# A change to a kernel

A Trainium2 kernel in raw Bass. Each change is traced through the code before it is run; then its result is given, and at the end why.

## The inputs

From the reference program:

~~~python
D_MODEL = 1024
BATCH = 1
SEQ = 256
DEPTH = 2
HEAD_DIM = 64
ROT_DIM = HEAD_DIM // 4
ROPE_THETA = 500000.0
NORM_EPS = 1e-6
NEG_INF = -1e30
MOBA_HEADS = 8
MOBA_BLOCK = 256
MOBA_TOPK = 3
MOBA_Q_CHUNK = 32
NSA_HEADS = 8
NSA_KV_HEADS = 2
NSA_GROUP = NSA_HEADS // NSA_KV_HEADS
NSA_CMP_LEN = 32
NSA_CMP_STRIDE = 16
NSA_CMP_HIDDEN = 256
NSA_SEL_BLOCK = 64
NSA_SEL_TOPK = 16
NSA_WINDOW = 512
NSA_Q_CHUNK = 32
NSA_FORCE = 1e4
DIFF_HEADS = 8
DIFF_QK_DIM = HEAD_DIM
DIFF_V_DIM = 2 * HEAD_DIM
DIFF_Q_CHUNK = 128
FFN_HIDDEN = -(-8 * D_MODEL // (3 * 256)) * 256
MOBA_W = MOBA_HEADS * HEAD_DIM
NSA_Q_W = NSA_HEADS * HEAD_DIM
NSA_KV_W = 3 * 2 * NSA_KV_HEADS * HEAD_DIM
NSA_GATE_W = 3 * NSA_HEADS
SPARSE_IN = 3 * MOBA_W + NSA_Q_W + NSA_KV_W + NSA_GATE_W
SPARSE_SPLITS = [MOBA_W, 2 * MOBA_W, 3 * MOBA_W, 3 * MOBA_W + NSA_Q_W, 3 * MOBA_W + NSA_Q_W + NSA_KV_W]
SPARSE_OUT = MOBA_W + NSA_Q_W
DIFF_OUT = DIFF_HEADS * DIFF_V_DIM
DEPTH_2 = 1
GRID_W = 64
EPS = 1e-6
def setup_inputs(seed=0):
    out = dict(first_inputs(seed))
    for name, value in second_inputs(seed + 1).items():
        if name != "x":
            out[name + "_2"] = value
    return out
def setup_inputs(seed=0):
    import zlib
    import numpy as np
    out = dict(_drawn_inputs(seed))
    spreads = {}
    factors = {'attn_norm': 3.66,
     'moba_q_norm': 8.0,
     'moba_k_norm': 8.0,
     'nsa_q_norm': 8.0,
     'nsa_k_norm': 8.0,
     'nsa_cmp_pos': 6.029,
     'diff_q_norm': 7.973,
     'diff_k_norm': 8.0,
     'diff_out_norm': 4.986,
     'ctx_2': 2.796,
     'c_ctx_2': 4.506,
     'ada_b_2': 3.192,
     'norm_g_2': 5.607,
     'dn_norm_g_2': 8.0,
     'final_g_2': 2.799}
    for name, (base, spread) in spreads.items():
        noise = np.random.default_rng([zlib.crc32(name.encode()), seed]).standard_normal(out[name].shape)
        drawn = base * np.exp(spread * noise) if base else spread * noise
        out[name] = jnp.asarray(drawn.astype(out[name].dtype))
    for name, factor in factors.items():
        out[name] = (out[name] * factor).astype(out[name].dtype)
    return out
~~~

## The kernel

This version passes the check below. Parts that the changes do not touch are left out, as marked.

~~~python
import math
from contextlib import ExitStack
import concourse.bass as bass
import numpy as np
from concourse import mybir
ALU = mybir.AluOpType
ACT = mybir.ActivationFunctionType
AX = mybir.AxisListType
F32 = mybir.dt.float32
F32R = mybir.dt.float32r
I32 = mybir.dt.int32
U32 = mybir.dt.uint32
P = 128
D = 1024
KT = D // P
S = 256
TT = S // P
EPS = 1e-6
NEG = -1e30
CW = 512
WIDE = CW // 2
AW = 2 * D
# ... lines 23 to 35 left out
DN_HEADS = 8
DN_CONV = 5
ROW = 64
NKEYS = 128
TOPK = 16
PHEADS = 8
EARLY = 64
SC = 384
class Stage:
    def __init__(self, nc, name):
        self.nc, self.name, self.stack, self.sems = nc, name, ExitStack(), []
# ... lines 47 to 50 left out
        for sem in self.sems:
# ... lines 52 to 55 left out
    def sb(self, name, shape, dtype=F32):
        return self.stack.enter_context(self.nc.sbuf_tensor(f"{self.name}_{name}", shape, dtype))
    def ps(self, name, shape):
        return self.stack.enter_context(self.nc.psum_tensor(f"{self.name}_{name}", shape, F32))
    def sem(self, name):
        self.sems.append(self.nc.alloc_semaphore(f"{self.name}_{name}"))
        return self.sems[-1]
# ... lines 63 to 67 left out
class InOrder:
    def __init__(self, engine, done):
        self.engine, self.done, self.n = engine, done, 0
# ... lines 71 to 74 left out
class Counted:
    def __init__(self, engine, done):
        self.engine, self.done, self.n = engine, done, 0
# ... lines 78 to 81 left out
    def wait(self, n):
        if n:
            self.engine.wait_ge(self.done, n)
def row_chunk(weights, chunk):
    n, c = divmod(chunk, KT)
# ... lines 87 to 98 stand in the diff
            for _, row, columns in self.vectors:
                if n * AW < columns:
                    yield row[:, n * AW:(n + 1) * AW], self.bias[n * AW:(n + 1) * AW]
    def zero(self, pool):
        for part, _ in self.parts():
            pool.memset(part, 0.0).then_inc(self.zeroed, 1)
    def load_bias(self, sp):
        for n, (part, bias) in enumerate(self.parts()):
            sp.wait_ge(self.zeroed, n + 1)
# ... lines 108 to 121 stand in the diff
            dve.wait_ge(self.bias_loaded, 16 * len(list(self.parts())))
        for silu_c, row, columns in self.vectors:
            if n * AW >= columns:
                continue
            acc = row[:, n * AW:(n + 1) * AW]
            last = dve.scalar_tensor_tensor(acc, w, silu_c[:, c:c + 1], acc, ALU.mult, ALU.add)
        last.then_inc(self.folded, 1)
class Sums:
    def __init__(self, nc, k, st, row, jobs, banks):
        self.k, self.row, self.jobs, self.banks = k, row, jobs, banks
        self.psum = st.ps("sum_psum", [P, banks, CW])
        self.summed, self.moved = (st.sem(n) for n in ("summed", "sum_moved"))
    def sum(self, pe):
        for n, j in enumerate(self.jobs):
            if n >= self.banks:
                pe.wait_ge(self.moved, n - self.banks + 1)
            pe.matmul(self.psum[:, n % self.banks, :], self.k["ones"][:], self.row[:, j * CW:(j + 1) * CW], start=True,
                      stop=True).then_inc(self.summed, 1)
    def move(self, act):
        for n, j in enumerate(self.jobs):
            act.wait_ge(self.summed, n + 1)
            act.copy(self.row[:, j * CW:(j + 1) * CW], self.psum[:, n % self.banks, :]).then_inc(self.moved, 1)
class Feed:
    def __init__(self, st, name, sources, slots):
        self.sources, self.slots, self.ring = sources, slots, len(slots)
        self.loaded = [st.sem(f"{name}_loaded{i}") for i in range(self.ring)]
    def slot(self, j):
        return self.slots[j % self.ring]
    def load(self, sp, j):
        to = self.slot(j)[:, 0:self.sources[j].shape[-1]]
        sp.dma_start(to, self.sources[j]).then_inc(self.loaded[j % self.ring], 16)
# ... lines 153 to 155 left out
    def wait(self, engine, j):
        engine.wait_ge(self.loaded[j % self.ring], 16 * (j // self.ring + 1))
def ring_slots(st, name, columns, ring=3):
    w = st.sb(name, [P, ring, columns])
    return [w[:, i, :] for i in range(ring)]
PIECES = 4
# ... lines 162 to 164 left out
        "incl": pst.sb("incl", [P, 2, P]),
# ... lines 166 to 171 left out
        "silu_c": pst.sb("silu_c", [P, 3, KT]),
# ... lines 173 to 182 left out
        ring = 4
# ... lines 184 to 187 left out
        vectors = st.ps("vectors", [P, 4, CW])
        psum = st.ps("psum", [P, 4, CW])
        slot_loaded = [st.sem(f"slot_loaded{i}") for i in range(ring)]
        pos_loaded, x_loaded, c_loaded, gains_loaded, b_loaded, filled, freq_set, reduced, tables, dve_done = (
            st.sem(n) for n in ("pos_loaded", "x_loaded", "c_loaded", "gains_loaded", "b_loaded", "filled",
                                "freq_set", "reduced", "tables", "dve_done"))
        c_ready, product, summed, squared, mean_ready, root_ready, h_ready, turned, hi_ready, copied = (
            st.sem(n) for n in ("c_ready", "product", "summed", "squared", "mean_ready", "root_ready", "h_ready",
                                "turned", "hi_ready", "copied"))
        source, bias = weights
        x = k["x"]
        silu_c = k["silu_c"][:, 0, :]
        groups = [(t, half) for t in range(TT) for half in range(2)]
        scale_first = (2, 3, 0, 1)
        block = st.block()
# ... lines 203 to 330 left out
                dve.tensor_tensor(target(k["h_lo"], n), turned_tile(n), target(k["h_hi"], n).bitcast(F32),
                                  ALU.subtract).then_inc(copied, 1)
# ... lines 333 to 357 left out
                act.copy(target(k["h_hi"], n), turned_tile(n)).then_inc(hi_ready, 1)
def normed(nc, k, name, x, g, shift, scale, out_t=None, row=None, loads=(), feeds=()):
# ... lines 360 to 364 left out
        squared, mean_ready, root_ready, h_ready, turned, copied, dve_done, hi_ready, extra = (
            st.sem(n) for n in ("squared", "mean_ready", "root_ready", "h_ready", "turned", "copied", "dve_done",
                                "hi_ready", "extra"))
        sums = Sums(nc, k, st, row[0], [row[1] + n for n in (2, 3, 0, 1)], 4) if row else None
        block = st.block()
# ... lines 370 to 376 left out
        def _(sp):
            for to, of in loads:
                sp.dma_start(to, of).then_inc(extra, 16)
            for feed in feeds:
                feed.begin(sp)
            if loads:
                sp.wait_ge(extra, 16 * len(loads))
# ... lines 384 to 391 left out
                act.copy(target(k["h_hi"] if out_t is None else out_t, n), turned_tile(n)).then_inc(hi_ready, 1)
# ... lines 393 to 407 left out
                dve.tensor_tensor(target(k["h_lo"], n), turned_tile(n), target(k["h_hi"], n).bitcast(F32),
                                  ALU.subtract).then_inc(copied, 1)
# ... lines 410 to 450 left out
def turn(nc, k, name, z, blocks, out_t, transfers=()):
    with Stage(nc, name) as st:
        banks = 6
        psum = st.ps("psum", [P, banks, CW])
        turned, copied = st.sem("turned"), st.sem("copied")
        moved = st.sem("moved")
        pairs = [blocks[i:i + 2] for i in range(0, len(blocks), 2)]
        block = st.block()
        @block.sync
        def _(sp):
            for to, of, arrived in transfers:
                sp.dma_start(to, of).then_inc(arrived, 16)
# ... lines 463 to 480 left out
        def _(dve):
            for n in range(0, len(pairs), 2):
                dve.wait_ge(turned, n + 1)
                dve.tensor_copy(*source(n)).then_inc(copied, 1)
        @block.scalar
        def _(act):
            for n in range(1, len(pairs), 2):
                act.wait_ge(turned, n + 1)
                act.copy(*source(n)).then_inc(moved, 1)
def project(nc, k, name, h_t, chunks, feed, residual=None, out=None, ada=None, row=None, loads=()):
    with Stage(nc, name) as st:
        beside = Modulation(nc, k, st, *ada) if ada else None
        sums = Sums(nc, k, st, row[0], row[1], 2) if row else None
        extra = st.sem("extra")
        halves = list(range(ada[2], ada[3])) if ada else []
        ring = feed.ring
        h_hi, h_lo = k["h_hi"], k["h_lo"]
        w_hi, w_lo = (st.sb(n, [P, 2, KT * WIDE], F32R) for n in ("w_hi", "w_lo"))
        tmp = st.sb("tmp", [P, 2, WIDE])
        psum = st.ps("psum", [P, 4, CW])
        h_hi_ready, h_split, w_hi_ready, w_split, product, taken, scaled, moved = (st.sem(n) for n in (
            "h_hi_ready", "h_split", "w_hi_ready", "w_split", "product", "taken", "scaled", "moved"))
        jobs = [(j, t) for j in range(len(chunks)) for t in range(TT)]
        block = st.block()
# ... lines 505 to 510 left out
        def low_w(engine, j):
            for p, cols in enumerate(parts(j)):
                engine.wait_ge(w_hi_ready, p + 1 if j == 0 else PIECES + j)
                engine.tensor_tensor(w_lo[:, j % 2, cols], feed.slot(j)[:, cols], w_hi[:, j % 2, cols].bitcast(F32),
                                     ALU.subtract).then_inc(w_split, 1)
                if j == 0 and h_t is not None:
                    low_h(engine, p)
# ... lines 518 to 538 left out
            def _(pool):
                beside.zero(pool)
# ... lines 541 to 610 left out
        beside = Modulation(nc, k, st, *ada)
        folds = list(range(ada[2], ada[3]))
        ring = feed.ring
        known = []
        for _, _, _, gain in groups:
            if not any(gain is g for g in known):
                known.append(gain)
        heads = [n // span for _, span, n, _ in groups for _ in range(span)]
        ends, at = {}, -1
        for group in groups:
# ... lines 621 to 624 left out
        h_hi, h_lo = k["h_hi"], k["h_lo"]
        w_hi, w_lo = (st.sb(n, [P, 2, KT * WIDE], F32R) for n in ("w_hi", "w_lo"))
        sq = st.sb("sq", [P, TT, most * HEAD])
# ... lines 628 to 630 left out
        banks = 8
        psum = st.ps("psum", [P, banks, CW])
        w_hi_ready, w_split, product, taken, moved, placed = (st.sem(n) for n in (
            "w_hi_ready", "w_split", "product", "taken", "moved", "placed"))
        gains_loaded, squared, summed, mean_ready, root_ready, factor_ready, rotated = (st.sem(n) for n in (
            "gains_loaded", "squared", "summed", "mean_ready", "root_ready", "factor_ready", "rotated"))
        jobs = [(j, t) for j in range(len(chunks)) for t in range(TT)]
        block = st.block()
# ... lines 639 to 661 left out
        def _(pool):
            beside.zero(pool)
# ... lines 664 to 683 left out
            def low_w(j):
                for p, cols in enumerate(parts(j)):
                    dve.wait_ge(w_hi_ready, p + 1 if j == 0 else PIECES + j)
                    dve.tensor_tensor(w_lo[:, j % 2, cols], feed.slot(j)[:, cols], w_hi[:, j % 2, cols].bitcast(F32),
                                      ALU.subtract).then_inc(w_split, 1)
# ... lines 689 to 743 left out
            def high_w(j):
                feed.wait(act, j)
                if j >= 2:
                    act.wait_ge(product, TT * (j - 1))
                for cols in parts(j):
                    act.copy(w_hi[:, j % 2, cols], feed.slot(j)[:, cols]).then_inc(w_hi_ready, 1)
# ... lines 750 to 791 left out
        beside = Modulation(nc, k, st, *ada)
# ... lines 793 to 812 left out
        block = st.block()
# ... lines 814 to 823 left out
        def _(pool):
            beside.zero(pool)
# ... lines 826 to 882 left out
            def fold(first, last):
                for n in range(first, last):
                    beside.fold(dve, halves[n])
# ... lines 886 to 931 left out
    pairs = []
# ... lines 933 to 939 left out
        ring = 3
# ... lines 941 to 944 left out
        ps = st.ps("ps", [P, 2, 2, CW])
        pp = st.ps("pp", [P, 2, CW])
        po = st.ps("po", [P, 2, CW])
        scored, masked, neg_max, exped, probs, turned, pt_ready, attended, stored, dve_done = (
            st.sem(n) for n in ("scored", "masked", "neg_max", "exped", "probs", "turned", "pt_ready",
                                "attended", "stored", "dve_done"))
        block = st.block()
        parts = ((0, P), (P, SC))
# ... lines 953 to 955 left out
        def _(sp):
            for feed in feeds:
                feed.begin(sp)
# ... lines 959 to 1067 left out
    ring = 3
# ... lines 1069 to 1073 left out
        py = st.ps("py", [P, TT * 2, CW])
# ... lines 1075 to 1077 left out
        gate, spare = feed_v.slot(n_tiles - 3), feed_v.slot(n_tiles - 2)
        tmp = spare.rearrange("p (a n) -> p a n", a=2)
        block = st.block()
# ... lines 1081 to 1164 left out
def chunked(source, width, first=0):
    return [(source[j], first + j * WIDE, WIDE) for j in range(width // WIDE)]
def fed(st, chunks, slots=None):
    return Feed(st, "in", [source for source, _, _ in chunks], slots or ring_slots(st, "w", KT * WIDE))
# ... lines 1169 to 1179 left out
                h_t = sb.sb("h_t", [P, KT, S])
# ... lines 1181 to 1222 left out
def feed_forward(nc, k, ins, layer, m, g, ada, row=None, loads=(), gate_row=None):
    with Stage(nc, f"ffnw{layer}") as sf:
        columns, rows = ins[f"ffn_columns{layer}"], ins[f"ffn_rows{layer}"]
        feeds = (Feed(sf, "u", [columns[i] for i in range(FFN_CHUNKS)], ring_slots(sf, "u", 2 * D)),
                 Feed(sf, "v", [rows[i] for i in range(FFN_CHUNKS)], ring_slots(sf, "v", D)))
# ... lines 1228 to 1273 left out
        def _(pool):
            beside.zero(pool)
# ... lines 1276 to 1397 left out
            def _(pe):
                made.sum(pe)
# ... lines 1400 to 1402 left out
        def _(sp):
            sp.dma_start(g[:], gain.partition_broadcast(P)).then_inc(loaded, 16)
            for feed in feeds:
                feed.begin(sp)
        @block.scalar
        def _(act):
            if gate is not None:
                act.activation(gate, gate, ACT.Silu).then_inc(gated, 1)
            act.wait_ge(mean_ready, 1)
            act.activation(ss[:], ss[:], ACT.Sqrt).then_inc(root_ready, 1)
            if made:
                made.move(act)
# ... lines 1415 to 1555 left out
            def low_w(h):
                pool.wait_ge(w_hi_ready, h + 1)
                pool.tensor_tensor(w_lo[:, h % 2, :], w[:, h % ring, :], w_hi[:, h % 2, :].bitcast(F32), ALU.subtract
                                   ).then_inc(w_split, 1)
# ... lines 1560 to 1663 left out
            def high_w(h):
                act.wait_ge(w_loaded[h % ring], 16 * (h // ring + 1))
                if h >= 2:
                    act.wait_ge(multiplied, h - 1)
                act.copy(w_hi[:, h % 2, :], w[:, h % ring, :]).then_inc(w_hi_ready, 1)
# ... lines 1669 to 1703 left out
def delta_qkv(nc, k, ins, h_t, q_t, k_t, v_t, y, feed):
    with Stage(nc, "dnqkv") as st:
# ... lines 1706 to 1716 left out
        def _(sp):
            sp.dma_start(taps[:], ins["dn_conv"]).then_inc(taps_loaded, 16)
            for b in range(ring, blocks):
                sp.wait_ge(w_split, b - ring + 1)
                feed.load(sp, b)
        @block.gpsimd
        def _(pool):
            for b in range(blocks):
                pool.wait_ge(w_hi_ready, b + 1)
                pool.tensor_tensor(w_lo[:, b % 2, :], feed.slot(b), w_hi[:, b % 2, :].bitcast(F32), ALU.subtract
                                   ).then_inc(w_split, 1)
# ... lines 1728 to 1744 left out
        def _(dve):
# ... lines 1746 to 1752 left out
            for b in range(blocks):
# ... lines 1754 to 1758 left out
                for tap in (0, 1, 3, 4):
                    s = tap - mid
                    for lo, hi, row in ((0, S, ROW), (S, XC, S)):
# ... lines 1762 to 1764 left out
                        of = psum[:, b % 4, lo:hi].rearrange("p (r w) -> p r w", w=row)[
# ... lines 1766 to 1771 left out
        def _(act):
            def high_w(b):
                feed.wait(act, b)
                if b >= 2:
                    act.wait_ge(product, b - 1)
                act.copy(w_hi[:, b % 2, :], feed.slot(b)).then_inc(w_hi_ready, 1)
            high_w(0)
            for c in range(KT):
                act.copy(h_hi[:, c, :], h_t[:, c, :]).then_inc(h_hi_ready, 1)
            high_w(1)
            for b in range(blocks):
                kind, h = b // KT, b % KT
                n = S if b < KT else XC
                to = q_t[:, h, :] if kind == 0 else (k_t, v_t)[kind - 1][h // 4][:, h % 4, 0:n]
                if b + 2 < blocks:
# ... lines 1787 to 1806 stand in the diff
        len_q = st.sb("len_q", [P, TT, DH])
# ... lines 1808 to 1844 stand in the diff
                for h in range(DN_HEADS):
                    at = t * DN_HEADS + h
# ... lines 1847 to 1885 stand in the diff
            act.wait_ge(go_ready, 3)
            act.copy(parts[:, 0:TT, 2, 0, :], to_go[:, 0:TT, 2, :]).then_inc(hi_ready, 1)
            act.activation(k_scale[:], to_go[:, :, 1, :], ACT.Exp).then_inc(exps, 1)
            act.activation(q_scale[:], to_go[:, 0:TT, 2, :], ACT.Exp).then_inc(exps, 1)
# ... lines 1890 to 1907 stand in the diff
                of = e[:, :, lo:lo + DH]
                step(dve.tensor_scalar(of, v, -1.0, None, ALU.mult))
# ... lines 1910 to 1922 stand in the diff
                                     ALU.mult).then_inc(g_ready, 1)
            dve.wait_ge(norm_logged, 2)
            step(dve.tensor_tensor(low_b[:], low_b[:], e[:, :, 0:DH], ALU.subtract))
            for d in range(2):
                heads = slice(d * DN_HEADS, (d + 1) * DN_HEADS)
# ... lines 1928 to 1951 stand in the diff
    BANKS, RING = 4, 3
    with Stage(nc, "dnmat") as st:
        dt = st.sb("dt", [P, RING, 2, 2, P])
        pick = st.sb("pick", [P, DH])
        sel = st.sb("sel", [P, DH, P], F32R)
# ... lines 1957 to 1962 stand in the diff
        sel_made, sel_ready, mask_ready, grams, summed, decays, used = (
            st.sem(n) for n in ("sel_made", "sel_ready", "mask_ready", "grams", "summed", "decays", "used"))
        rows = dg["rows"]
# ... lines 1966 to 1971 stand in the diff
                pair, h0 = units[u]
                if u >= 2:
                    pe.wait_ge(used, done_by[u - 2])
                for n in range(2):
                    for m, t in enumerate((2 * pair, 2 * pair + 1)):
# ... lines 1977 to 1987 left out
            for j, (u, d, kind) in enumerate(jobs):
# ... lines 1989 to 1994 left out
                bank = pexp[:, j % BANKS, :]
# ... lines 1996 to 2006 left out
        def _(dve):
            dve.tensor_tensor(pick[:], k["ident"][:, 0:DH], k["ident"][:, DH:2 * DH], ALU.add).then_inc(sel_made, 1)
            dve.wait_ge(sel_made, 1)
            dve.tensor_copy(sel[:], pick[:].unsqueeze(2).broadcast_to([P, DH, P])).then_inc(sel_ready, 1)
            for j, (u, d, kind) in enumerate(jobs):
                pair, h0 = units[u]
                grid = (pgram if kind else pkq)[:, u % 2, :].rearrange("p (h t s) -> p h t s", h=2, t=2)
                to = (at_m if kind else qd)[:, 2 * pair:2 * pair + 2, d, h0:h0 + 2, :].rearrange("p t h s -> p h t s")
# ... lines 2015 to 2020 stand in the diff
            act.copy(masks[:, 0], k["decay_mask"][:]).then_inc(mask_ready, 1)
            act.copy(masks[:, 1], k["strict"][:]).then_inc(mask_ready, 1)
            act.wait_ge(sel_made, 1)
            act.activation(minus[:], pick[:].unsqueeze(2).broadcast_to([P, DH, P]), ACT.Copy, scale=-1.0
# ... lines 2025 to 2183 left out
def delta_recurrence(nc, k, dg, q_t, k_t, k_tok, v_tok, inv_t, qd, o):
# ... lines 2185 to 2188 left out
    with Stage(nc, "dnrec") as st:
# ... lines 2190 to 2323 left out
        def _(dve):
            done = Counted(dve, dve_done)
            def right_side(i):
# ... lines 2327 to 2330 left out
                scaled = done.at(dve.tensor_tensor(r, four(pks[:, i % 2, :]), factor("k_scale", i), ALU.mult))
# ... lines 2332 to 2334 left out
            def finish(i):
# ... lines 2336 to 2345 left out
                if t < TT:
# ... lines 2347 to 2349 left out
                    to, inner = four(o[:, t, cols]), four(poi[:, n % 2, :])
                    if any(job[0] == t and job[2] == g for job in jobs[:i]):
                        dve.wait_ge(out_done, n)
                        part = done.at(dve.tensor_tensor(to, to, inner, ALU.add))
                        done.wait(part)
                        inner = to
                    dve.tensor_tensor(to, inner, tmp[:, n % 2], ALU.add).then_inc(out_done, 1)
            for i in range(n_jobs + 2):
                if FIRST <= i < n_jobs:
# ... lines 2359 to 2365 stand in the diff
        turned, copied, moved = st.sem("turned"), st.sem("copied"), st.sem("moved")
        jobs = [(v_t, out, t, g) for v_t, out in pairs for t in range(TILES) for g in range(2)]
# ... lines 2368 to 2373 stand in the diff
        def _(pe):
            for n, (v_t, _, t, g) in enumerate(jobs):
                if n >= banks:
                    prior = n - banks
                    pe.wait_ge(copied if prior % 2 == 0 else moved, prior // 2 + 1)
# ... lines 2379 to 2383 left out
        def _(dve):
            for n in range(0, len(jobs), 2):
                _, out, t, g = jobs[n]
                dve.wait_ge(turned, n + 1)
                dve.tensor_copy(out[:, t, g * CW:(g + 1) * CW], psum[:, n % banks, :]).then_inc(copied, 1)
        @block.scalar
        def _(act):
            for n in range(1, len(jobs), 2):
                _, out, t, g = jobs[n]
                act.wait_ge(turned, n + 1)
                act.copy(out[:, t, g * CW:(g + 1) * CW], psum[:, n % banks, :]).then_inc(moved, 1)
def delta_layer(nc, k, ins, mod, modc, free):
    x = k["x"]
    m = [mod[:, i * D:(i + 1) * D] for i in range(6)]
    with Stage(nc, "dn") as st:
        o = modc[:].rearrange("p (t d) -> p t d", t=TT)
        gate = mod[:, 0:2 * D].rearrange("p (t d) -> p t d", t=TT)
        with Stage(nc, "dna") as sa:
            q_t = free[:, TILES * D:6 * D].rearrange("p (h s) -> p h s", h=DN_HEADS)
            k_t = sa.sb("k_t", [P, DN_HEADS, XC])
            k_halves = [k_t[:, 0:4, :], k_t[:, 4:8, :]]
            v_tok = sa.sb("v_tok", [P, TILES, D])
            dg = {n: sa.sb(n, [P, TILES, DH]) for n in ("beta", "k_scale", "exp_rest", "exp_last")}
            dg["q_scale"] = sa.sb("q_scale", [P, TT, DH])
            dg["rows"] = sa.sb("rows", [P, 2 * TILES + TT, P], F32R)
            with Stage(nc, "dnb") as sb:
                h_t = sb.sb("h_t", [P, KT, XC])
                feed = Feed(sb, "qkv", [ins["dn_w_qkv"][b] for b in range(3 * KT)],
                            [free[:, i * D:(i + 1) * D] for i in range(1, 4)])
                with Stage(nc, "dnc") as sc:
                    ctx = sc.sb("ctx", [P, TT, D])
                    g = free[:, 0:D]
                    normed(nc, k, "dnorm", x, g, m[0], m[1], h_t[:, :, 0:S], row=(mod, 0),
                           loads=[(ctx[:], ins["ctx"].rearrange("(t p) d -> p t d", p=P))])
                    normed(nc, k, "dcnorm", ctx, g, None, None, h_t[:, :, S:XC], row=(modc, 0), feeds=(feed,))
                v_t = [row.rearrange("p (h s) -> p h s", h=4) for row in (modc[:, 0:2 * D], mod[:, 0:2 * D])]
                delta_qkv(nc, k, ins, h_t, q_t, k_halves, v_t, v_tok[:, 0, :].rearrange("p (a n) -> p a n", a=2), feed)
# ... lines 2421 to 2434 stand in the diff
        chunks = chunked(ins["dn_w_out"], D)
        feed = fed(st, chunks)
        head_norm(nc, k, "dnon", o, ins["dn_norm_g"], 1.0, gate=gate, row=(mod, (4, 5, 10, 11)), feeds=(feed,))
        turn(nc, k, "dnot", o, [i * P for i in range(KT)], h_t)
        project(nc, k, "dnout", h_t, chunks, feed, residual=(x, m[2]),
                loads=[(m[0], ins["norm_g2"][1].partition_broadcast(P))], row=(mod, (6, 7, 8, 9)))
def peer_scores(nc, k, ins, scores, feed, copies):
    with Stage(nc, "pq") as st:
# ... lines 2443 to 2446 left out
        h_hi, h_lo = k["h_hi"], k["h_lo"]
        w_hi, w_lo = (st.sb(n, [P, 2, KT * WIDE], F32R) for n in ("w_hi", "w_lo"))
        q_t = st.sb("q_t", [P, 16, S])
# ... lines 2450 to 2452 left out
        keys_loaded, w_hi_ready, w_split, product, q_ready, scored, stored, copied = (
            st.sem(n) for n in ("keys_loaded", "w_hi_ready", "w_split", "product", "q_ready", "scored", "stored",
# ... lines 2455 to 2469 left out
        def _(dve):
            for j in range(n_chunks):
                for p, cols in enumerate(parts(j)):
                    dve.wait_ge(w_hi_ready, p + 1 if j == 0 else PIECES + j)
                    dve.tensor_tensor(w_lo[:, j % 2, cols], feed.slot(j)[:, cols], w_hi[:, j % 2, cols].bitcast(F32),
                                      ALU.subtract).then_inc(w_split, 1)
# ... lines 2476 to 2505 left out
            def high_w(j):
                feed.wait(act, j)
                if j >= 2:
                    act.wait_ge(product, per * (j - 1))
                for cols in parts(j):
                    act.copy(w_hi[:, j % 2, cols], feed.slot(j)[:, cols]).then_inc(w_hi_ready, 1)
# ... lines 2512 to 2563 left out
            def step(instruction):
                done.wait(done.at(instruction))
# ... lines 2566 to 2802 left out
        def _(sp):
            sp.dma_start(g, ins["final_g"].partition_broadcast(P)).then_inc(loaded, 16)
            for t in range(TT):
                sp.wait_ge(ready, t + 1)
                sp.dma_start(out[t * P:(t + 1) * P, :], x[:, t, :]).then_inc(stored, 16)
            sp.wait_ge(stored, 16 * TT)
        @block.scalar
        def _(act):
            for t in range(TT):
                act.activation(junk, x[:, t, :], ACT.Square, accum_out=ss[:, t:t + 1]).then_inc(squared, 1)
                act.wait_ge(squared, t + 1)
            act.wait_ge(mean_ready, 1)
            act.activation(ss[:], ss[:], ACT.Sqrt).then_inc(root_ready, 1)
# ... lines 2816 to 2922 left out
~~~

## The check

Each version is built for the chip and then run in the instruction-level simulator with its race detector on. The run must end, and the outputs must be finite and agree with the reference within bounds. A version can fail by a data race, a semaphore race, a deadlock, NaN or inf, wrong values, a read of memory that it has not written, or a refusal by the build. The simulator fills memory that was never written with NaN and refuses most reads of bytes that still belong to an earlier tile.

## Change 1, to the kernel above

~~~diff
--- before.py
+++ after.py
@@ -87,12 +87,15 @@
     tiles = AW // WIDE
     return weights[n * tiles:(n + 1) * tiles, :, c, :].rearrange("j p n -> p j n")
 class Modulation:
-    def __init__(self, nc, k, st, weights, vectors, first, last):
+    def __init__(self, nc, k, st, weights, vectors, first, last, slots=None):
         (self.weights, self.bias), self.vectors, self.first = weights, vectors, first
         self.starts = [n for n in range(3) if first <= n * KT < last]
         self.zeroed, self.bias_loaded = st.sem("ada_zeroed"), st.sem("ada_bias_loaded")
-        self.w = st.sb("ada_w", [P, 2, AW // WIDE, WIDE])
-        self.w_loaded = [st.sem(f"ada_w_loaded{i}") for i in range(2)]
+        if slots is None:
+            w = st.sb("ada_w", [P, 2, AW])
+            slots = [w[:, i, :] for i in range(2)]
+        self.slots = slots
+        self.w_loaded = [st.sem(f"ada_w_loaded{i}") for i in range(len(slots))]
         self.folded = st.sem("ada_folded")
     def parts(self):
         for n in self.starts:
@@ -108,14 +111,15 @@
             sp.dma_start(part[0:1, :], bias.unsqueeze(0)).then_inc(self.bias_loaded, 16)
     def load(self, sp, chunk):
         at = chunk - self.first
-        if at >= 2:
-            sp.wait_ge(self.folded, at - 1)
-        sp.dma_start(self.w[:, at % 2], row_chunk(self.weights, chunk)).then_inc(self.w_loaded[at % 2], 16)
+        if at >= len(self.slots):
+            sp.wait_ge(self.folded, at - len(self.slots) + 1)
+        to = self.slots[at % len(self.slots)].rearrange("p (j n) -> p j n", n=WIDE)
+        sp.dma_start(to, row_chunk(self.weights, chunk)).then_inc(self.w_loaded[at % len(self.slots)], 16)
     def fold(self, dve, chunk):
         at = chunk - self.first
         n, c = divmod(chunk, KT)
-        w = self.w[:, at % 2].rearrange("p j n -> p (j n)")
-        dve.wait_ge(self.w_loaded[at % 2], 16 * (at // 2) + 16)
+        w = self.slots[at % len(self.slots)]
+        dve.wait_ge(self.w_loaded[at % len(self.slots)], 16 * (at // len(self.slots)) + 16)
         if at and c:
             dve.wait_ge(self.folded, at)
         if c == 0:
@@ -1787,20 +1791,18 @@
                     high_w(b + 2)
                 act.wait_ge(conved, b + 1)
                 act.activation(to, y[:, b % 2, 0:n], ACT.Silu).then_inc(silued, 1)
-def delta_gates(nc, k, ins, h_t, q_t, k_tok, dg, ada):
+def delta_gates(nc, k, ins, h_t, q_t, k_tok, dg, small, chunks, feed, out, spare):
     beta, k_scale, q_scale, exp_rest, exp_last, rows = (dg[n] for n in (
         "beta", "k_scale", "q_scale", "exp_rest", "exp_last", "rows"))
+    w, dt, la, loaded = small
     wide = [P, TILES, DH]
+    h_hi, h_lo = k["h_hi"], k["h_lo"]
     with Stage(nc, "dngate") as st:
-        w = st.sb("w", [P, KT, 2 * DH])
-        dt = st.sb("dt", [P, DH])
-        la = st.sb("la", [P, DH])
         a = st.sb("a", wide)
         e = st.sb("e", [P, TILES, 2 * DH])
         low_b = st.sb("low_b", wide)
         eps = st.sb("eps", [P, 2])
-        square_q = st.sb("square_q", [P, DN_HEADS, S])
-        square_k = st.sb("square_k", [P, 2, D])
+        square_k = st.sb("square_k", [P, 2, CW])
         sum_k = st.sb("sum_k", [P, TILES, DN_HEADS])
         log_q = st.sb("log_q", [P, TT, DN_HEADS])
         len_k = st.sb("len_k", wide)
@@ -1808,37 +1810,76 @@
         to_go = st.sb("to_go", [P, TILES, 3, DH])
         parts = st.sb("parts", [P, TILES, 3, P // DH, DH], F32R)
         zero = st.sb("zero", [P, 1])
-        pba = st.ps("pba", [P, CW])
-        pq = st.ps("pq", [P, CW])
-        pg = st.ps("pg", [P, CW])
-        pl = st.ps("pl", [P, CW])
+        ba_t = st.sb("ba_t", [P, XC])
+        stack = st.sb("stack", [P, 2 * DH])
+        w_hi, w_lo = (st.sb(n, [P, 2, KT * WIDE], F32R) for n in ("w_hi", "w_lo"))
+        for_dve, for_act = st.ps("for_dve", [P, CW]), st.ps("for_act", [P, CW])
         pr = st.ps("pr", [P, 3, CW])
-        loaded, made, product, q_squared, q_summed, k_summed, neg_abs, exp_abs, one_plus, logged, norm_logged, g_ready, \
-            sums, zeroed, go_ready, hi_ready, parts_ready, turned, rest_ready, exps, dve_done = (st.sem(n) for n in (
-                "loaded", "made", "product", "q_squared", "q_summed", "k_summed", "neg_abs", "exp_abs", "one_plus",
-                "logged", "norm_logged", "g_ready", "sums", "zeroed", "go_ready", "hi_ready", "parts_ready", "turned",
-                "rest_ready", "exps", "dve_done"))
+        banks = 3
+        pgate = st.ps("pgate", [P, banks, CW])
+        pba, pg = for_dve[:, 0:TILES * 2 * DH], for_dve[:, TILES * 2 * DH:TILES * 3 * DH]
+        pq, pl = for_act[:, 0:TT * DN_HEADS], for_act[:, TT * DN_HEADS:TT * DN_HEADS + TILES * DH]
+        made, stack_made, ba_made, ba_moved, product, k_squared, q_squared, q_summed, k_summed, neg_abs, exp_abs, one_plus, \
+            logged, norm_logged, g_ready, sums, zeroed, go_ready, hi_ready, parts_ready, turned, rest_ready, exps, \
+            dve_done = (st.sem(n) for n in (
+                "made", "stack_made", "ba_made", "ba_moved", "product", "k_squared", "q_squared", "q_summed", "k_summed", "neg_abs",
+                "exp_abs", "one_plus", "logged", "norm_logged", "g_ready", "sums", "zeroed", "go_ready", "hi_ready",
+                "parts_ready", "turned", "rest_ready", "exps", "dve_done"))
+        h_hi_ready, h_split, w_hi_ready, w_split, projected, taken, moved = (st.sem(n) for n in (
+            "h_hi_ready", "h_split", "w_hi_ready", "w_split", "projected", "taken", "moved"))
         turns = [(t, v) for t in range(TILES) for v in range(3 if t < TT else 2)]
-        beside = Modulation(nc, k, st, *ada)
+        square_q = spare.rearrange("p (h s) -> p h s", h=DN_HEADS)
+        jobs = [(j, t) for j in range(len(chunks)) for t in range(TT)]
+        ring = feed.ring
         block = st.block()
+        def pieces(j):
+            n = KT * WIDE
+            step = n // PIECES if j == 0 else n
+            return [slice(at, at + step) for at in range(0, n, step)]
         @block.sync
         def _(sp):
-            sp.dma_start(w[:].rearrange("p c n -> p (c n)"), ins["dn_w_ba"]).then_inc(loaded, 16)
-            sp.dma_start(dt[:], ins["dn_dt_bias"].partition_broadcast(P)).then_inc(loaded, 16)
-            sp.dma_start(la[:], ins["dn_a_log"].partition_broadcast(P)).then_inc(loaded, 16)
-            for chunk in range(ada[2], ada[3]):
-                beside.load(sp, chunk)
+            for j in range(ring, len(chunks)):
+                sp.wait_ge(w_split, PIECES + j - ring)
+                feed.load(sp, j)
         @block.gpsimd
         def _(pool):
             pool.memset(eps[:, 0:1], EPS).then_inc(made, 1)
             pool.memset(eps[:, 1:2], EPS * P).then_inc(made, 1)
+            for n in range(2 * TILES):
+                of = k_tok[:, n // 2, n % 2 * CW:(n % 2 + 1) * CW]
+                if n >= 2:
+                    pool.wait_ge(k_summed, n - 1)
+                pool.tensor_tensor(square_k[:, n % 2], of, of, ALU.mult).then_inc(k_squared, 1)
         @block.tensor
         def _(pe):
+            def job(n):
+                j, t = jobs[n]
+                if j:
+                    pe.wait_ge(w_split, PIECES + j)
+                if n >= banks:
+                    prior = n - banks
+                    pe.wait_ge(taken if prior % 2 == 0 else moved, prior // 2 + 1)
+                bank = pgate[:, n % banks, 0:WIDE]
+                tokens = slice(t * P, (t + 1) * P)
+                for c in range(KT):
+                    if n == 0 and c % 2 == 0:
+                        pe.wait_ge(w_split, c // 2 + 1)
+                        pe.wait_ge(h_split, c // 2 + 1)
+                    cols = slice(c * WIDE, (c + 1) * WIDE)
+                    pe.matmul(bank, h_hi[:, c, tokens], w_hi[:, j % 2, cols], start=(c == 0), stop=False)
+                    pe.matmul(bank, h_hi[:, c, tokens], w_lo[:, j % 2, cols], start=False, stop=False)
+                    last = pe.matmul(bank, h_lo[:, c, tokens], w_hi[:, j % 2, cols], start=False, stop=(c == KT - 1))
+                last.then_inc(projected, 1)
             pe.wait_ge(loaded, 48)
+            for c in range(KT):
+                group = slice(c % 4 * 2 * DH, (c % 4 + 1) * 2 * DH)
+                last = pe.matmul(pr[group, 0, :], w[:, c, :], h_t[:, c, :], start=(c < 4), stop=(c >= KT - 4))
+            last.then_inc(ba_made, 1)
+            pe.wait_ge(stack_made, 1)
+            pe.wait_ge(ba_moved, 1)
             for t in range(TILES):
-                for c in range(KT):
-                    last = pe.matmul(pba[:, t * 2 * DH:(t + 1) * 2 * DH], h_t[:, c, t * P:(t + 1) * P], w[:, c, :],
-                                     start=(c == 0), stop=(c == KT - 1))
+                last = pe.matmul(pba[:, t * 2 * DH:(t + 1) * 2 * DH], ba_t[:, t * P:(t + 1) * P], stack[:], start=True,
+                                 stop=True)
             last.then_inc(product, 1)
             pe.wait_ge(q_squared, 1)
             for t in range(TT):
@@ -1847,39 +1888,62 @@
                     last = pe.matmul(pq[:, at:at + 1], square_q[:, h, t * P:(t + 1) * P], k["ones"][:, 0:1], start=True,
                                      stop=True)
             last.then_inc(q_summed, 1)
+            for n in range(2):
+                job(n)
             pe.wait_ge(g_ready, 1)
-            for t in range(TILES):
-                for d in range(2):
-                    at = t * DH + d * DN_HEADS
-                    pe.matmul(pg[:, at:at + DN_HEADS], k["incl"][:, d, :], a[:, t, d * DN_HEADS:(d + 1) * DN_HEADS],
-                              start=True, stop=True)
+            for d in range(2):
+                heads = slice(d * DN_HEADS, (d + 1) * DN_HEADS)
+                pe.matmul(pg.rearrange("p (t n) -> p t n", t=TILES)[:, :, heads], k["incl"][:, d, :], a[:, :, heads],
+                          start=True, stop=True)
             pe.matmul(pl[:, 0:TILES * DH], k["ones"][:], a[:].rearrange("p t n -> p (t n)"), start=True,
                       stop=True).then_inc(sums, 1)
+            for n in range(2, 5):
+                job(n)
             pe.wait_ge(parts_ready, 2)
             for n, (t, v) in enumerate(turns):
                 last = pe.transpose(pr[:, n // 4, n % 4 * P:(n % 4 + 1) * P],
                                     parts[:, t, v].rearrange("p a n -> p (a n)").bitcast(F32), k["ident"][:])
             last.then_inc(turned, 1)
+            for n in range(5, len(jobs)):
+                job(n)
         @block.scalar
         def _(act):
-            act.activation(square_q[:], q_t, ACT.Square).then_inc(q_squared, 1)
-            act.copy(zero[:], k["ident"][:, 0:1]).then_inc(zeroed, 1)
-            act.wait_ge(zeroed, 1)
-            act.activation(parts[:].rearrange("p t v a n -> p (t v a n)"), zero[:].broadcast_to([P, TILES * 3 * P]),
-                           ACT.Copy, scale=0.0).then_inc(zeroed, 1)
+            def high_w(j):
+                feed.wait(act, j)
+                if j >= 2:
+                    act.wait_ge(projected, TT * (j - 1))
+                for p, cols in enumerate(pieces(j)):
+                    act.copy(w_hi[:, j % 2, cols], feed.slot(j)[:, cols]).then_inc(w_hi_ready, 1)
+                    if j == 0:
+                        act.copy(h_hi[:, 2 * p:2 * p + 2, :], h_t[:, 2 * p:2 * p + 2, 0:S]).then_inc(h_hi_ready, 1)
+            def move(n):
+                j, t = jobs[n]
+                act.wait_ge(projected, n + 1)
+                act.copy(out[:, t, chunks[j][1]:chunks[j][1] + WIDE], pgate[:, n % banks, 0:WIDE]).then_inc(moved, 1)
+            act.activation(square_q, q_t, ACT.Square).then_inc(q_squared, 1)
+            high_w(0)
+            act.wait_ge(ba_made, 1)
+            act.copy(ba_t[:], pr[:, 0, :]).then_inc(ba_moved, 1)
+            high_w(1)
             act.wait_ge(loaded, 48)
             act.activation(la[:], la[:], ACT.Exp).then_inc(exp_abs, 1)
             act.wait_ge(neg_abs, 2)
             act.activation(beta[:], beta[:], ACT.Exp, scale=-1.0).then_inc(exp_abs, 1)
             act.activation(e[:], e[:], ACT.Exp).then_inc(exp_abs, 1)
+            act.wait_ge(one_plus, 1)
+            act.activation(e[:], e[:], ACT.Ln).then_inc(logged, 1)
             act.wait_ge(made, 2)
             act.wait_ge(q_summed, 1)
             act.activation(log_q[:].rearrange("p t h -> p (t h)"), pq[:, 0:TT * DN_HEADS], ACT.Ln, bias=eps[:, 1:2],
                            scale=float(P)).then_inc(norm_logged, 1)
-            act.wait_ge(k_summed, TILES)
+            act.wait_ge(k_summed, 2 * TILES)
             act.activation(sum_k[:], sum_k[:], ACT.Ln, bias=eps[:, 0:1]).then_inc(norm_logged, 1)
-            act.wait_ge(one_plus, 1)
-            act.activation(e[:], e[:], ACT.Ln).then_inc(logged, 1)
+            act.copy(zero[:], k["ident"][:, 0:1]).then_inc(zeroed, 1)
+            act.wait_ge(zeroed, 1)
+            act.activation(parts[:].rearrange("p t v a n -> p (t v a n)"), zero[:].broadcast_to([P, TILES * 3 * P]),
+                           ACT.Copy, scale=0.0).then_inc(zeroed, 1)
+            move(1)
+            high_w(2)
             act.wait_ge(zeroed, 2)
             act.wait_ge(go_ready, 2)
             act.copy(parts[:, :, 0:2, 0, :], to_go[:, :, 0:2, :]).then_inc(hi_ready, 1)
@@ -1890,18 +1954,38 @@
             act.wait_ge(rest_ready, 1)
             act.activation(exp_last[:].rearrange("p t n -> p (t n)"), pl[:, 0:TILES * DH], ACT.Exp).then_inc(exps, 1)
             act.activation(exp_rest[:], exp_rest[:], ACT.Exp).then_inc(exps, 1)
+            move(3)
+            high_w(3)
+            move(5)
+            move(7)
         @block.vector
         def _(dve):
             step = InOrder(dve, dve_done)
-            for t in range(TILES):
-                sq = square_k[:, t % 2]
-                step(dve.tensor_tensor(sq, k_tok[:, t], k_tok[:, t], ALU.mult))
-                dve.tensor_reduce(sum_k[:, t], sq.rearrange("p (h d) -> p h d", h=DN_HEADS), AX.X, ALU.add
-                                  ).then_inc(k_summed, 1)
-            for chunk in range(ada[2], ada[2] + 2):
-                beside.fold(dve, chunk)
+            def low_w(j):
+                for p, cols in enumerate(pieces(j)):
+                    dve.wait_ge(w_hi_ready, p + 1 if j == 0 else PIECES + j)
+                    dve.tensor_tensor(w_lo[:, j % 2, cols], feed.slot(j)[:, cols], w_hi[:, j % 2, cols].bitcast(F32),
+                                      ALU.subtract).then_inc(w_split, 1)
+                    if j == 0:
+                        dve.wait_ge(h_hi_ready, p + 1)
+                        dve.tensor_tensor(h_lo[:, 2 * p:2 * p + 2, :], h_t[:, 2 * p:2 * p + 2, 0:S],
+                                          h_hi[:, 2 * p:2 * p + 2, :].bitcast(F32), ALU.subtract).then_inc(h_split, 1)
+            def take(n):
+                j, t = jobs[n]
+                dve.wait_ge(projected, n + 1)
+                dve.tensor_copy(out[:, t, chunks[j][1]:chunks[j][1] + WIDE], pgate[:, n % banks, 0:WIDE]).then_inc(taken, 1)
+            def sum_of_squares(t):
+                for half in range(2):
+                    dve.wait_ge(k_squared, 2 * t + half + 1)
+                    dve.tensor_reduce(sum_k[:, t, 4 * half:4 * half + 4],
+                                      square_k[:, half].rearrange("p (h d) -> p h d", h=4), AX.X, ALU.add
+                                      ).then_inc(k_summed, 1)
+            dve.tensor_reduce(stack[:], k["ident"][:].rearrange("p (j n) -> p n j", n=2 * DH), AX.X, ALU.add
+                              ).then_inc(stack_made, 1)
+            low_w(0)
+            sum_of_squares(0)
             dve.wait_ge(product, 1)
-            ba = pba[:, 0:TILES * 2 * DH].rearrange("p (t n) -> p t n", t=TILES)
+            ba = pba.rearrange("p (t n) -> p t n", t=TILES)
             dve.tensor_copy(beta[:], ba[:, :, 0:DH]).then_inc(neg_abs, 1)
             step(dve.tensor_tensor(a[:], ba[:, :, DH:2 * DH], dt[:].unsqueeze(1).broadcast_to(wide), ALU.add))
             for lo, v in ((0, ba[:, :, 0:DH]), (DH, a[:])):
@@ -1910,13 +1994,15 @@
                 last = dve.tensor_tensor(of, of, v, ALU.min)
             last.then_inc(neg_abs, 1)
             step(dve.tensor_scalar(low_b[:], ba[:, :, 0:DH], 0.0, None, ALU.min))
+            sum_of_squares(1)
+            low_w(1)
             dve.wait_ge(exp_abs, 3)
             dve.tensor_scalar(e[:], e[:], 1.0, None, ALU.add).then_inc(one_plus, 1)
             step(dve.tensor_scalar(beta[:], beta[:], 1.0, None, ALU.add))
             step(dve.reciprocal(beta[:], beta[:]))
             step(dve.tensor_scalar(a[:], a[:], 0.0, None, ALU.max))
-            for chunk in range(ada[2] + 2, ada[3]):
-                beside.fold(dve, chunk)
+            sum_of_squares(2)
+            sum_of_squares(3)
             dve.wait_ge(logged, 1)
             step(dve.tensor_tensor(a[:], a[:], e[:, :, DH:2 * DH], ALU.add))
             dve.scalar_tensor_tensor(a[:], a[:], -1.0, la[:].unsqueeze(1).broadcast_to(wide), ALU.mult,
@@ -1928,24 +2014,30 @@
                 step(dve.tensor_scalar(len_k[:, :, heads], sum_k[:], -0.5, None, ALU.mult))
                 step(dve.tensor_scalar(len_q[:, :, heads], log_q[:], -0.5, None, ALU.mult))
             step(dve.tensor_tensor(low_b[:], low_b[:], len_k[:], ALU.add))
+            take(0)
             dve.wait_ge(sums, 1)
-            total = pl[:, 0:TILES * DH].rearrange("p (t n) -> p t n", t=TILES)
-            so_far = pg[:, 0:TILES * DH].rearrange("p (t n) -> p t n", t=TILES)
+            total = pl.rearrange("p (t n) -> p t n", t=TILES)
+            so_far = pg.rearrange("p (t n) -> p t n", t=TILES)
             dve.tensor_tensor(to_go[:, :, 0], so_far, len_k[:], ALU.subtract).then_inc(go_ready, 1)
             dve.tensor_tensor(to_go[:, :, 1], so_far, low_b[:], ALU.add).then_inc(go_ready, 1)
             dve.tensor_tensor(to_go[:, 0:TT, 2], so_far[:, 0:TT], len_q[:], ALU.add).then_inc(go_ready, 1)
             dve.wait_ge(go_ready, 3)
             dve.tensor_tensor(exp_rest[:], total, to_go[:, :, 0], ALU.subtract).then_inc(rest_ready, 1)
+            take(2)
+            low_w(2)
             dve.wait_ge(hi_ready, 2)
             dve.tensor_tensor(parts[:, :, 0:2, 1, :], to_go[:, :, 0:2, :], parts[:, :, 0:2, 0, :].bitcast(F32),
                               ALU.subtract).then_inc(parts_ready, 1)
             dve.tensor_tensor(parts[:, 0:TT, 2, 1, :], to_go[:, 0:TT, 2, :], parts[:, 0:TT, 2, 0, :].bitcast(F32),
                               ALU.subtract).then_inc(parts_ready, 1)
+            take(4)
+            low_w(3)
             dve.wait_ge(turned, 1)
             dve.wait_ge(exps, 4)
             for v, n in ((0, 4), (1, 4), (2, len(turns) - 8)):
                 step(dve.tensor_copy(rows[:, 4 * v:4 * v + n, :], pr[:, v, 0:n * P].rearrange("p (n s) -> p n s", n=n)))
-def delta_matrices(nc, k, dg, q_t, k_t, at_m, qd):
+            take(6)
+def delta_matrices(nc, k, dg, q_t, k_t, at_m, qd, ada, spare):
     units = [(pair, h) for pair in range(TILES // 2) for h in range(0, DN_HEADS, 2)]
     jobs = [(u, d, kind) for u, (pair, _) in enumerate(units) for d in range(2) for kind in ((0, 1) if pair == 0 else (1,))]
     done_by = [sum(1 for j in jobs if j[0] <= u) for u in range(len(units))]
@@ -1957,6 +2049,8 @@
         minus = st.sb("minus", [P, DH, P], F32R)
         eye = st.sb("eye", [P, P], F32R)
         masks = st.sb("masks", [P, 2, 2, P], F32R)
+        beside = Modulation(nc, k, st, *ada, slots=[spare])
+        fold_after = {3 + 6 * n: chunk for n, chunk in enumerate(range(ada[2], ada[3]))}
         pgram = st.ps("pgram", [P, 2, CW])
         pkq = st.ps("pkq", [P, 2, CW])
         pexp = st.ps("pexp", [P, BANKS, CW])
@@ -1966,6 +2060,10 @@
         block = st.block()
         def row_of(t, v):
             return 3 * t + v if t < TT else 3 * TT + 2 * (t - TT) + v
+        @block.sync
+        def _(sp):
+            for chunk in range(ada[2], ada[3]):
+                beside.load(sp, chunk)
         @block.tensor
         def _(pe):
             def gram(u):
@@ -2015,6 +2113,8 @@
                 dve.wait_ge(grams, u + 1)
                 dve.wait_ge(decays, j + 1)
                 dve.tensor_tensor(to, grid, dt[:, j % RING], ALU.mult).then_inc(used, 1)
+                if j in fold_after:
+                    beside.fold(dve, fold_after[j])
         @block.scalar
         def _(act):
             act.copy(eye[:], k["ident"][:]).then_inc(mask_ready, 1)
@@ -2359,7 +2459,7 @@
                     right_side(i)
                 if i >= 2:
                     finish(i - 2)
-def turn_back(nc, k, name, pairs, feeds):
+def turn_back(nc, k, name, pairs, feeds, transfers=()):
     with Stage(nc, name) as st:
         banks = 6
         psum = st.ps("psum", [P, banks, CW])
@@ -2368,6 +2468,8 @@
         block = st.block()
         @block.sync
         def _(sp):
+            for to, of, arrived in transfers:
+                sp.dma_start(to, of).then_inc(arrived, 16)
             for feed in feeds:
                 feed.begin(sp)
         @block.tensor
@@ -2421,14 +2523,21 @@
                 k_tok = free[:, 0:TILES * D].rearrange("p (t d) -> p t d", t=TILES)
                 chunks = chunked(ins["dn_w_gate"], D)
                 with Stage(nc, "dnw") as sf:
-                    feed = fed(sf, chunks)
-                    turn_back(nc, k, "dnv", [(v_t, v_tok), (k_halves, k_tok)], (feed,))
-                    project(nc, k, "dngp", h_t[:, :, 0:S], chunks, feed, out=gate)
-                delta_gates(nc, k, ins, h_t, q_t, k_tok, dg,
-                            ((ins["ada_w2"], ins["ada_b2"]), [(k["silu_c"][:, 1, :], mod, 6 * D)], 20, 24))
+                    feed = fed(sf, chunks, ring_slots(sf, "w", KT * WIDE, 2))
+                    w_ba = sf.sb("w_ba", [P, KT, 2 * DH])
+                    dt, la = (sf.sb(n, [P, DH]) for n in ("dt", "la"))
+                    ba_loaded = sf.sem("ba_loaded")
+                    turn_back(nc, k, "dnv", [(v_t, v_tok), (k_halves, k_tok)], (feed,), transfers=[
+                        (w_ba[:].rearrange("p c n -> p (c n)"), ins["dn_w_ba"], ba_loaded),
+                        (dt[:], ins["dn_dt_bias"].partition_broadcast(P), ba_loaded),
+                        (la[:], ins["dn_a_log"].partition_broadcast(P), ba_loaded)])
+                    delta_gates(nc, k, ins, h_t, q_t, k_tok, dg,
+                                (w_ba, dt, la, ba_loaded), chunks, feed, gate,
+                                modc[:])
             at_m = sa.sb("at_m", [P, TILES, 2, DN_HEADS, P])
             qd = sa.sb("qd", [P, TT, 2, DN_HEADS, P])
-            delta_matrices(nc, k, dg, q_t, k_t, at_m, qd)
+            delta_matrices(nc, k, dg, q_t, k_t, at_m, qd,
+                           ((ins["ada_w2"], ins["ada_b2"]), [(k["silu_c"][:, 1, :], mod, 6 * D)], 20, 24), modc[:])
             delta_inverse(nc, k, at_m)
             delta_recurrence(nc, k, dg, q_t, k_t, k_tok, v_tok, at_m, qd, o)
         h_t = st.sb("o_t", [P, KT, S])
~~~

### Trace

1. Hunks in order.
 - `Modulation` takes optional `slots`; load and fold index by `len(self.slots)`.
 - `delta_gates` gains the gate projection (`chunks`, `feed`, `out`), takes its small weights ready allocated, squares q into `spare`, and folds no modulation. `pba`/`pg` share bank `for_dve`; `pq`/`pl` share bank `for_act`; `pr` has 3 banks and `pgate` 3.
 - In it, Pool squares k, PE computes ba in four partition groups, and ACT and DVE split weights and empty `pgate`. ACT's `Ln` of `e` (`logged`) moves ahead of `log_q`.
 - `delta_matrices` gets the folds with the one slot `modc[:]`. `turn_back` gets `transfers`. The caller's ring becomes 2.

2. Modulation with one slot. Chunks are 20 to 23, so `at` is 0..3. At 0 loads at once; at 1 waits `folded` 1; at 3 waits 3. The fold waits for 16, 32, 48, 64. With `divmod(20, 8)` = (2, 4), `c` is never 0 and `starts` is empty, so the absent `zero` is not missed. `fold_after` keys are 3, 9, 15, 21. Jobs number 4·2·2 + 4·2·1 = 24, so all four folds run. A slot has AW = 2048 columns, which `modc[:]` must have since `o` views it as TT × D. The row written is `mod[:, 4096:6144]`, clear of `gate` in 0:2048.

3. PSUM space: 1 + 1 + 3 + 3 = 8 banks of 2 KiB. That fits exactly. In `for_dve`, `pba` is 0:128 and `pg` 128:192. In `for_act`, `pq` is 0:16 and `pl` 16:80.

4. ba by groups. `pr[group, 0, :]` covers 32 partitions at 0, 32, 64, 96, with 512 columns. `start=(c < 4)` opens each group once and c = 4..7 adds. Does the start at c = 1 clear c = 0's bits? The Trainium skill, on PSUM, gives the zero region as the bank times the written quadrants, so each group keeps its own. `stack[p, n]` sums the identity over j, giving 1 where p mod 32 = n, so `ba_t.T @ stack` adds the four groups. PE waits `stack_made` and `ba_moved`. The later transposes into `pr` bank 0 come after that wait, so the reuse is ordered.

5. k squares. Pool n = 0, 1 run free; n = 2 waits `k_summed` 1, n = 7 waits 6. DVE waits `2 * t + half + 1` and writes four heads per half. The total is 8, matching `2 * TILES`. Pool touches SBUF only.

6. Weight ring. SP loads j = 2 at `w_split` 4 (all of `low_w(0)`) and j = 3 at 5. ACT's reads of those slots precede, since `low_w` waits `w_hi_ready`. `high_w(2)` waits `projected` 2 and `high_w(3)` waits 4, so both halves of `w_hi` are free; `low_w` follows them. Job 0 takes its pieces by `c // 2 + 1` of `w_split` and `h_split`.

7. Gate banks. Even jobs go to `take`, odd to `move`. Job 3 waits `taken` 1, job 4 `moved` 1, job 5 `taken` 2, job 6 `moved` 2, job 7 `taken` 3; each is the occupant three earlier.

8. Deadlock. PE waits for `ba_moved`, which ACT posts after `high_w(0)`; that depends on SP's first loads only. Jobs 0 and 1 need `low_w(0)`, which DVE does early. `g_ready` needs `logged`, which needs `one_plus`, after `low_w(1)`; `high_w(1)` precedes on ACT. Job 4 needs `low_w(2)`, after `take(2)`; `high_w(2)` follows `move(1)`. `low_w(3)` needs `high_w(3)`, after `move(3)`, job 3 already done. `turned` needs `parts_ready`, posted before `take(4)`. Jobs 5 to 7 then meet their counts. No cycle appears.

9. `for_dve`. DVE's reads of `pba` end with the `low_b` step, whose wait precedes the instruction that posts `g_ready`; PE writes `pg` only after that. Ordered.

10. `for_act`. ACT reads `pq` in `act.activation(log_q..., pq[:, 0:TT * DN_HEADS], ACT.Ln, ...)` and posts `norm_logged`. PE writes `pl` in the same bank, all 128 partitions, after `pe.wait_ge(g_ready, 1)`. Does `g_ready` follow the read? DVE posts it after `dve.wait_ge(logged, 1)`, one add and one multiply; `dve.wait_ge(norm_logged, 2)` stands after it. Before the change `logged` was posted after both `norm_logged` activations, so ACT's queue ordered the read. Now the order is `ACT.Ln).then_inc(logged, 1)`, then the `pq` read. `logged` therefore says nothing about it.

11. Is there another path? PE between `q_summed` and `pl` waits only `w_split`, `h_split` and `g_ready`. `w_split` to 4 comes from `high_w(0)`, before the read. `exp_abs` 3 is also earlier. `move(1)` is later, and PE waits `moved` only from job 4, after `pl`. So nothing orders the ACT read with the PE write. The bytes differ (columns 0:16 against 16:80), but the skill's PSUM page says a TensorE write and a ScalarE read of one bank and quadrant collide even at disjoint columns, and asks for guarding by bank. Likely timing keeps them apart: ACT's read starts about when DVE resumes, and PE still has two `pg` matmuls first. That is no ordering.

12. The other use of `pl`: DVE's `total` read precedes `rest_ready`, on which ACT waits before `exp_last`. DVE has also waited `norm_logged` 2 by then. Ordered.

13. Operands and space. `spare` holds 8 × 256 = 2048 columns; `v_t` in `modc` and `mod` was consumed by `turn_back`. `pg`'s strided output takes 32 columns from a rhs of the same shape. The small loads post 48 in all, and PE and ACT wait 48; DVE's reads of `dt` and `la` follow through `product` and `exp_abs`. In SBUF the old peak here was about 58 KiB (ring of three and splits); the new one is about 64 KiB. The other residents are partly unprinted, so a total cannot be formed.

14. Weighing. Arithmetic, counters and slots close. What remains is step 10: a same-bank ACT read and PE write that no semaphore orders, caused by the hoisted `logged` together with the merged bank. A detector that judges by order and by bank would report it; one that looks only at bytes or at actual timing would not. Space is a lesser doubt. The forecast is a bank conflict on `for_act`.

Verdict before the run: it fails with a data race (chance of passing: 40 in 100).

### Result

The version failed with a data race.

~~~text
PsumBankConflict: PSUM bank conflict (core 0): PE WRITE(dngate_for_act) and the earlier Activation READ(dngate_for_act) both use PSUM bank 1, partitions 0-31, and nothing orders them: the earlier instruction is Activation instruction #646 and engine PE is only synchronized with Activation instructions through #645.
Prior Instruction I-10887 : ACT Activation wait:S[dngate_q_summed]>=1 out=[dt.float32@dngate_log_q_set:[[16, 128], [1, 16]]] in=[dt.float32@dngate_for_act_set:[[512, 128], [1, 16]], dt.float32@dngate_eps_set+1:[[2, 128], [1, 1]], 128, 0] func=ActivationFunctionType.Ln  update:S[dngate_norm_logged]++1
Current Instruction I-10695 :  PE Matmult out=[dt.float32@dngate_for_act_set+16:[[512, 128], [1, 64]]] in=[dt.float32@dngate_a_set:[[64, 128], [1, 64]], dt.float32@all_ones_set:[[128, 128], [1, 128]]] start_tensor_calc=True stop_tensor_calc=True tile_size=(128, 128) tile_position=(0, 0)  update:S[dngate_sums]++1
~~~

## Trying a fix

Steps 10 and 11 found this. Activation #646 is the `log_q` read at `dngate_for_act` columns 0:16; the PE write at `+16` is the `pl` matmul. PE reaches only #645, the hoisted `logged` Ln. Waiting for `norm_logged` 1 there supplies the missing order and keeps the hoist.

~~~diff
--- before.py
+++ after.py
@@ -1896,4 +1896,5 @@
                 pe.matmul(pg.rearrange("p (t n) -> p t n", t=TILES)[:, :, heads], k["incl"][:, d, :], a[:, :, heads],
                           start=True, stop=True)
+            pe.wait_ge(norm_logged, 1)
             pe.matmul(pl[:, 0:TILES * DH], k["ones"][:], a[:].rearrange("p t n -> p (t n)"), start=True,
                       stop=True).then_inc(sums, 1)
~~~

The first `norm_logged` increment comes from the `log_q` read itself, so the PE write now follows it. ACT needs only `made`, `q_summed` and its earlier work by then, all independent of `sums`, so no cycle arises. The second increment follows on ACT's queue. Space is unchanged. The remaining risk is a later fault in the gate jobs, the one-slot folds or the values, which the first stop hid. Chance of passing: 85 in 100.

The patched version passed the check.

The run confirms that the added wait orders the `pl` write after the `log_q` read, and the later jobs, folds and values also passed; the patched version was not run on a chip. The patch cures the fault. It keeps the merged banks and the hoisted `logged`, and gives up only the freedom to start `pl`, and the PE work queued behind it, before `log_q` is done; the two `pg` matmuls still go ahead of the wait.

## Why change 1 failed

The deciding rule is to guard PSUM by bank and quadrant, even at disjoint columns, as the Trainium skill's PSUM page asks. By that page an overlap on a chip raises `PSUM_COLLISION` and can spoil the read. In the earlier kernel `pq` and `pl` were separate one-bank tensors, and `logged` came after both `norm_logged` activations, so PE's wait for `g_ready` covered the read as well.

The trace in hindsight. Steps 10 and 11 decided it and hold. The result settles the doubt of step 14: for accesses by different engines to PSUM, the checker judges by order and by bank and quadrant, not by bytes. The patched version passes with the merged banks, the one-slot folds and the ring of 2 unchanged, so the deadlock check of step 8 and the space doubt of step 13 close as far as the check goes. Step 9 rested on `InOrder`, whose wait is left out. Step 11's "Likely timing keeps them apart" was a guess that no run shown tests.

To carry over. When PSUM tensors are merged into one bank or an engine's instructions are reordered, check every two accesses by different engines to one bank and quadrant, reads and writes alike and disjoint columns included. The later one must wait on a semaphore chain that begins at the completion of the earlier one, or of an instruction ordered after it.
